# A change to a kernel

A Trainium2 kernel in raw Bass. Each change is traced through the code before it is run; then its result is given, and at the end why.

## The inputs

From the reference program:

~~~python
D_MODEL = 1024
BATCH = 1
SEQ = 512
DEPTH = 1
DEC_BATCH = 8
DEC_SEQ = 4
PAST_LEN = 256
PAGE_SIZE = 128
HEAD_DIM = 64
H_A = 6
H_B = 6
C_GROUPS = 4
C_GROUP_DIM = 64
W_A = H_A * HEAD_DIM
W_B = H_B * HEAD_DIM
W_C = C_GROUPS * C_GROUP_DIM
MIX_WIDTH = W_A + W_B + W_C
IN_WIDTH = 3 * W_A + 3 * W_B + 2 * W_C
MOBA_BLOCK = 256
MOBA_TOPK = 3
MOBA_QBLOCK = 64
SB_QBLOCK = 128
CHUNK = 128
D_FF = 4 * D_MODEL
DEEPNORM_ALPHA = (2 * DEPTH) ** 0.25
DEEPNORM_BETA = (8 * DEPTH) ** -0.25
LN_EPS = 1e-5
kernel_name = 'hymba_moba_stickbreak_gmlp_deepnorm_step'
_drawn_inputs = setup_inputs
def setup_inputs(seed: int = 0) -> dict:
    key = jax.random.key(seed)
    ks = jax.random.split(key, 24)
    n_pages = PAST_LEN // PAGE_SIZE
    n_used = DEC_BATCH * n_pages
    n_pool = n_used + n_used // 4
    f32 = jnp.float32
    nrm = lambda k, shape, s: jax.random.normal(k, shape, f32) * s
    cshape = (DEPTH, n_pool, PAGE_SIZE, H_A, HEAD_DIM)
    cshape_b = (DEPTH, n_pool, PAGE_SIZE, H_B, HEAD_DIM)
    page_table = jax.random.permutation(ks[6], n_pool)[:n_used].astype(jnp.int32).reshape(DEC_BATCH, n_pages)
    w_in = nrm(ks[7], (DEPTH, D_MODEL, IN_WIDTH), D_MODEL ** -0.5)
    col = jnp.arange(IN_WIDTH)
    is_value = ((col >= 2 * W_A) & (col < 3 * W_A)) | ((col >= 3 * W_A + 2 * W_B) & (col < 3 * W_A + 3 * W_B))
    w_in = w_in * jnp.where(is_value, DEEPNORM_BETA, 1.0).astype(f32)
    return {
        'x_prompt': nrm(ks[0], (BATCH, SEQ, D_MODEL), 1.0),
        'x_sample': nrm(ks[1], (DEC_BATCH, DEC_SEQ, D_MODEL), 1.0),
        'cache_k_a': nrm(ks[2], cshape, 1.0),
        'cache_v_a': nrm(ks[3], cshape, 1.0),
        'cache_k_b': nrm(ks[4], cshape_b, 1.0),
        'cache_v_b': nrm(ks[5], cshape_b, 1.0),
        'page_table': page_table,
        'ln_in_g': 1.0 + nrm(ks[8], (D_MODEL,), 0.02),
        'ln_in_b': nrm(ks[9], (D_MODEL,), 0.02),
        'w_in': w_in,
        'w_out': nrm(ks[10], (DEPTH, MIX_WIDTH, D_MODEL), MIX_WIDTH ** -0.5 * DEEPNORM_BETA),
        'w_spatial': nrm(ks[11], (DEPTH, C_GROUPS, CHUNK, CHUNK), CHUNK ** -0.5),
        'b_spatial': 1.0 + nrm(ks[12], (DEPTH, C_GROUPS, CHUNK), 0.1),
        'ln_c_g': 1.0 + nrm(ks[13], (DEPTH, C_GROUPS, C_GROUP_DIM), 0.02),
        'ln_c_b': nrm(ks[14], (DEPTH, C_GROUPS, C_GROUP_DIM), 0.02),
        'ln1_g': 1.0 + nrm(ks[15], (DEPTH, D_MODEL), 0.02),
        'ln1_b': nrm(ks[16], (DEPTH, D_MODEL), 0.02),
        'w_ff1': nrm(ks[17], (DEPTH, D_MODEL, D_FF), D_MODEL ** -0.5 * DEEPNORM_BETA),
        'w_ff2': nrm(ks[18], (DEPTH, D_FF, D_MODEL), D_FF ** -0.5 * DEEPNORM_BETA),
        'ln2_g': 1.0 + nrm(ks[19], (DEPTH, D_MODEL), 0.02),
        'ln2_b': nrm(ks[20], (DEPTH, D_MODEL), 0.02),
    }
def setup_inputs(seed=0):
    import zlib
    import numpy as np
    out = dict(_drawn_inputs(seed))
    spreads = {}
    factors = {'b_spatial': 2.86,
     'ln_c_b': 2.917,
     'ln1_g': 7.824,
     'ln1_b': 7.8,
     'ln2_g': 8.055,
     'ln2_b': 8.361}
    for name, (base, spread) in spreads.items():
        noise = np.random.default_rng([zlib.crc32(name.encode()), seed]).standard_normal(out[name].shape)
        drawn = base * np.exp(spread * noise) if base else spread * noise
        out[name] = __import__('jax').numpy.asarray(drawn.astype(out[name].dtype))
    for name, factor in factors.items():
        out[name] = (out[name] * factor).astype(out[name].dtype)
    return out
~~~

## The kernel

This version passes the check below. Parts that the changes do not touch are left out, as marked.

~~~python
from contextlib import ExitStack
import numpy as np
import concourse.bass as bass
from concourse import mybir
ALU = mybir.AluOpType
ACT = mybir.ActivationFunctionType
AX_X = mybir.AxisListType.X
F32 = mybir.dt.float32
F32R = mybir.dt.float32r
I32 = mybir.dt.int32
P = 128
D_MODEL = 1024
KT = D_MODEL // P
SEQ = 512
NB = 8
NQ = 4
NS = NB * NQ
T = SEQ + NS
HALF = T // 2
QT = SEQ // P
HD = 64
H = 6
PAIRS = H // 2
W_ATT = H * HD
GROUPS = 4
W_C = GROUPS * HD
PAST = 256
PAGE = 128
PAGES = PAST // PAGE
CHUNK = 128
# ... lines 31 to 36 left out
assert max(SEQ, PAST + NQ) <= 2 * MOBA_BLOCK and MOBA_TOPK >= 2
SLOPES = [0.25, 0.0625, 0.015625, 0.00390625, 0.5, 0.125]
NEG = -1e30
SK = PAST + NS
IN_UNITS = 22
OUT_UNITS = D_MODEL // P
FG = 4
NG = D_FF // (P * FG)
FF_UNITS = 2 * NG * FG
UNITS = IN_UNITS + OUT_UNITS + FF_UNITS
STAGE = 2
# ... lines 48 to 53 stand in the diff
    for name, cols in sizes:
        out[name] = (at, cols)
        at += cols
    return out, at
CONST, CONSTS = _pack(("ident", P), ("below_neg", P), ("upto", P), ("mean", P))
S_CONST, S_CONSTS = _pack(("s_bias", 2 * SK), ("s_neg", 2 * SK), ("s_head", W_ATT),
                          ("s_pick", 16), ("s_chunk", NS))
def hybrid_layer(nc, x_prompt, x_sample, weights, cache_k_a, cache_v_a, cache_k_b, cache_v_b,
# ... lines 62 to 67 left out
    x_rows = [x_prompt[0, t * P:(t + 1) * P, :] for t in range(QT)]
# ... lines 69 to 73 left out
    rows = [P] * QT + [NS]
    with ExitStack() as ctx:
        def sb(name, shape, dt=F32, to=None):
            return (to or ctx).enter_context(nc.sbuf_tensor(name, shape, dt))
        def sem(name):
            return ctx.enter_context(nc.semaphore(name))
        cst = sb("cst", [P, CONSTS])
        h_hi = sb("h_hi", [P, KT, T], F32R)
        h_lo = sb("h_lo", [P, KT, T], F32R)
        m_hi = sb("m_hi", [P, KT, T], F32R)
        m_lo = sb("m_lo", [P, KT, T], F32R)
        w_raw = sb("w_raw", [P, STAGE, KT * P])
        w_hi = sb("w_hi", [P, RING, KT * P], F32R)
# ... lines 87 to 92 stand in the diff
        id_r = sb("id_r", [P, P], F32R)
        below_r = sb("below_r", [P, P], F32R)
        early = ExitStack()
        s_cst = sb("s_cst", [P, S_CONSTS], to=early)
        sb_r = sb("sb_r", [P, 4, SK], F32R, to=early)
        k_t0 = sb("k_t0", [P, 2, PAGES, PAIRS, PAGE], to=early)
        ptab = sb("ptab", [1, NB * PAGES], I32, to=early)
        early.close()
        res = sb("res", [P, KT, T])
        ph = ExitStack()
        xin = sb("xin", [P, QT + 1, D_MODEL], to=ph)
        x_n = sb("x_n", [P, KT, T], to=ph)
# ... lines 105 to 108 left out
        x_rs = sb("x_rs", [P, QT + 1], to=ph)
        x_sh = sb("x_sh", [P, QT + 1], to=ph)
# ... lines 111 to 114 left out
        kv_new = [sb(f"kv_new{y}", [NS, 2, W_ATT], to=after_x) for y in range(2)]
# ... lines 116 to 139 left out
        v_pg = sb("v_pg", [P, 4, PAGES, W_ATT], to=sa)
        sw = [sb(f"sw{j}", [P, SK], to=sa) for j in range(2)]
        s_prob = sb("s_prob", [P, SK], to=sa)
        s_pt = sb("s_pt", [P, 3, P], to=sa)
        s_om = sb("s_om", [P, W_ATT], to=sa)
        s_st = sb("s_st", [P, 8], to=sa)
# ... lines 146 to 153 left out
        r_sum = sb("r_sum", [P, T], to=ff)
        sq_sum = sb("sq_sum", [P, T], to=ff)
# ... lines 156 to 158 left out
        wo_hi = sb("wo_hi", [P, OUT_UNITS - RING, KT * P], F32R, to=wo)
        wo_lo = sb("wo_lo", [P, OUT_UNITS - RING, KT * P], F32R, to=wo)
# ... lines 161 to 169 left out
        acc = ctx.enter_context(nc.psum_tensor("acc", [P, 4, 512], F32))
        s_bank = [ctx.enter_context(nc.psum_tensor(f"s_bank{j}", [P, 512], F32)) for j in range(2)]
        t_bank = ctx.enter_context(nc.psum_tensor("t_bank", [P, 512], F32))
        o_bank = ctx.enter_context(nc.psum_tensor("o_bank", [P, 512], F32))
        def c_(name, r=P, lo=0, hi=None):
            where, t = (CONST, cst) if name in CONST else (S_CONST, s_cst)
            at, n = where[name]
            return t[0:r, at + lo:at + (n if hi is None else hi)]
        def ident(r):
            return c_("ident", r, 0, r)
        x_loaded = [sem(f"x_loaded{t}") for t in range(QT + 1)]
        const_loaded = sem("const_loaded")
        x_rec, xn_even, xn_odd, hi_even, hi_odd, h_even, h_odd = (
            sem(n) for n in ("x_rec", "xn_even", "xn_odd", "hi_even", "hi_odd", "h_even", "h_odd"))
# ... lines 184 to 187 left out
        hi_done, lo_done = sem("hi_done"), sem("lo_done")
        half_done = sem("half_done")
        acc_act, acc_dve = sem("acc_act"), sem("acc_dve")
        x_stat, x_std, x_norm = sem("x_stat"), sem("x_std"), sem("x_norm")
# ... lines 192 to 202 left out
        o_ready, mhi_ready, m_ready = sem("o_ready"), sem("mhi_ready"), sem("m_ready")
        gelu_done, vt_ready, vt_read, v_chain, v_sq = sem("gelu_done"), sem("vt_ready"), sem("vt_read"), sem("v_chain"), sem("v_sq")
        mix_ready, mix_dve, mix_hi, mix_lo = sem("mix_ready"), sem("mix_dve"), sem("mix_hi"), sem("mix_lo")
# ... lines 206 to 212 left out
        st_pe, st_act, pv_pe, om_done, ot_pe, ot_hi, ot_lo = (sem(n) for n in ("st_pe", "st_act", "pv_pe", "om_done", "ot_pe", "ot_hi", "ot_lo"))
        r_ready, mean_pe, mean_sb, cent, sq_done, sq_pe, std_done, rstd_done = (sem(n) for n in ("r_ready", "mean_pe", "mean_sb", "cent", "sq_done", "sq_pe", "std_done", "rstd_done"))
        nrm, r_sums, sq_sums, h1_hi, h1_lo, res_a = (sem(n) for n in ("nrm", "r_sums", "sq_sums", "h1_hi", "h1_lo", "res_a"))
# ... lines 216 to 218 left out
        out_s = sem("out_s")
        d0, e4, y_rec = sem("d0"), sem("e4"), sem("y_rec")
        def x_rows_sb(t):
            return xin[0:rows[t], t, :]
# ... lines 223 to 228 stand in the diff
        def pt_bank(n):
            return t_bank[:, :] if n % 2 == 0 else acc[:, 2, :]
        def y_banks(t):
            return ((s_bank[0][:, :], s_bank[1][:, :]), (t_bank[:, :], o_bank[:, :]),
                    (acc[:, 0, :], acc[:, 1, :]), (acc[:, 2, :], acc[:, 3, :]))[t % 4]
        def keys_of(n):
            return k_t0[:, n % K_RING] if n % K_RING < 2 else k_t[:, n % K_RING - 2]
        def halves(hf):
            return slice(HALF * hf, HALF * (hf + 1))
# ... lines 238 to 241 left out
        MLP_TAIL = [("last", NG - 1)]
        UPS, DOWNS = FG, KT
        FF0 = IN_UNITS + OUT_UNITS
        def act_reads(n):
# ... lines 246 to 251 stand in the diff
            up = {"unit": FG, "tile": UPS, "act": UPS, "dve": UPS, "up": 1, "down": 0}
            down = {"unit": FG, "tile": DOWNS, "act": 0, "dve": 2 * DOWNS, "up": 0, "down": 1}
            before = [None]
            def run(c, segments):
# ... lines 256 to 260 left out
            c = run({"unit": FF0, "tile": FF0, "act": ACT0, "dve": DVE0, "up": 0, "down": 0}, MLP_HEAD)
            with eng.Fori(0, MLP_ROUNDS) as i:
                run({k: i * (2 * up[k] + 2 * down[k]) + c[k] for k in c}, MLP_BODY)
            run({k: c[k] + MLP_ROUNDS * (2 * up[k] + 2 * down[k]) for k in c}, MLP_TAIL)
# ... lines 265 to 274 stand in the diff
                    sp.wait_ge(lo_done, count)
                sp.dma_start(w_raw[:, slot, :], weights[u]).then_inc(w_loaded[slot], 16)
            def load_first(u):
                load_unit(u, u % STAGE, u - STAGE + 1 if u >= STAGE else None)
            def load_keys(n):
                y, b = divmod(n, NB)
                for pg in range(PAGES):
                    sp.dma_start(keys_of(n)[:, pg], key_pages[y][pages[PAGES * b + pg]]).then_inc(kp_loaded[n % K_RING], 16)
            for u in range(STAGE):
                load_first(u)
            sp.dma_start(cst[:, at + n:CONSTS], consts[:, at + n:CONSTS]).then_inc(const2_loaded, 16)
            sp.dma_start(dist[:, :], consts[:, CONSTS:CONSTS + SEQ]).then_inc(const2_loaded, 16)
            sp.dma_start(ptab[:, :], page_table.rearrange("(a b) p -> a (b p)", a=1)).then_inc(pt_loaded, 16)
            for u in range(STAGE, 8):
                load_first(u)
            sp.dma_start(s_cst[:, :], s_consts).then_inc(s_const_loaded, 16)
            sp.wait_ge(pt_loaded, 16)
# ... lines 292 to 297 left out
            sp.wait_ge(p_written, 8 * (2 * PAIRS - 1))
            sp.wait_ge(kv_t, 3 * (2 * PAIRS - 1))
            sp.wait_ge(z_copied, 2 * PAIRS - 1)
# ... lines 301 to 335 left out
            for t in range(QT + 1):
                dst = y_prompt[0, P * t:P * (t + 1), :] if t < QT else y_sample.rearrange("b t d -> (b t) d")
# ... lines 338 to 346 left out
        def _(pool):
# ... lines 348 to 397 left out
            for g in range(GROUPS):
                j, g2 = divmod(g, 2)
# ... lines 400 to 409 left out
            for u in range(IN_UNITS + RING, FF0):
                pool.wait_ge(hi_done, u + 1)
                pool.tensor_tensor(wo_lo[:, u - IN_UNITS - RING, :], w_raw[:, u % STAGE, :],
                                   wo_hi[:, u - IN_UNITS - RING, :].bitcast(F32), ALU.subtract).then_inc(lo_done, 1)
# ... lines 414 to 416 left out
            for k in range(KT):
                pool.tensor_scalar(res[:, k, :], res[:, k, :], lnp[:, 3, k:k + 1], ALPHA, ALU.add,
                                   ALU.mult).then_inc(res_a, 1)
# ... lines 420 to 428 left out
            for t in range(QT + 1):
                r = rows[t]
                pool.wait_ge(yt_read, 2 * t + 2)
                pool.tensor_tensor(y_n[0:r, t, 0:512], y_n[0:r, t, 0:512], ln2[0:r, 0, 0:512], ALU.mult).then_inc(y_g, 1)
                pool.wait_ge(y_g, t + 1)
                pool.tensor_tensor(y_n[0:r, t, 0:512], y_n[0:r, t, 0:512], ln2[0:r, 1, 0:512], ALU.add).then_inc(y_b, 1)
        @block.scalar
        def _(act):
            def hi_part(slot, stage, u, used, loaded):
                if used is not None:
                    act.wait_ge(half_done, used)
                act.wait_ge(w_loaded[stage], loaded)
                act.activation(w_hi[:, slot, :], w_raw[:, stage, :], ACT.Copy).then_inc(hi_done, 1)
# ... lines 442 to 459 stand in the diff
                for dst, src in zip((slice(0, SEQ), slice(SEQ, T)), xt_banks(k)):
                    act.activation(x_n[:, k, dst], src, ACT.Identity, bias=lnp[:, 1, k:k + 1],
                                   scale=lnp[:, 0, k:k + 1]).then_inc(xn_odd, 1)
                act.wait_ge(xn_odd, k + 1)
                act.activation(h_hi[:, k, :], x_n[:, k, :], ACT.Copy).then_inc(hi_odd, 1)
# ... lines 465 to 469 left out
            def read_half(u):
                i, j = divmod(u, 3)
                act.wait_ge(half_done, 2 * u + 1)
                src, scale = acc[:, 0, 0:HALF], 1.0
                if u >= 18:
                    act.activation(z_c[:, C_TILE[u - 18], 0:HALF], src, ACT.Copy).then_inc(acc_act, 1)
# ... lines 476 to 483 left out
                else:
                    act.activation(z_kv[i % 2][:, j - 1, 0:HALF], src, ACT.Copy).then_inc(acc_act, 1)
# ... lines 486 to 509 left out
            for n in range(ITEMS + 4):
# ... lines 511 to 513 left out
                if n < ITEMS and s < 2:
# ... lines 515 to 518 left out
                    dst = (k_tok, v_tok)[s][i % 2]
# ... lines 520 to 554 left out
            for j in range(2):
                act.activation(vt[:, 2 * j:2 * j + 2, :], acc[:, j, :], ACT.Copy).then_inc(vt_read, 1)
            act.wait_ge(vt_ready, 2)
            act.activation(vt[0:NS, QT, :], acc[0:NS, 0, 0:W_C], ACT.Copy).then_inc(vt_read, 1)
            act.wait_ge(acc_act, IN_UNITS)
            act.wait_ge(acc_dve, IN_UNITS)
# ... lines 561 to 565 left out
            act.activation(v_s[:, 2, :], v_s[:, 1, :], ACT.Sqrt, bias=eps[:, 0:1], scale=1.0 / HD).then_inc(v_sq, 1)
            for gi in range(1, 5):
                g = gi - 1
                y, grp = divmod(g, 2)
                if gi == 4:
                    act.wait_ge(v_chain, 8)
                    act.dma_start(v_c_sample.rearrange("l b t c -> (l b t) c"), vt[0:NS, QT, :]).then_inc(out_s, 16)
                    act.wait_ge(s_read, 6)
                    for yy in range(2):
                        for w in range(2):
                            act.dma_start(kv_sample[yy][w], kv_new[yy][:, w, :]).then_inc(out_s, 16)
                act.wait_ge(st_pe, g + 1)
                act.activation(s_pt[:, 0:2, :], o_bank[:, 0:2 * P], ACT.Copy).then_inc(st_act, 1)
                act.activation(s_pt[0:NS, 2, :], o_bank[0:NS, 2 * P:3 * P], ACT.Copy).then_inc(st_act, 1)
                if g < 3:
                    s_softmax(g + 1)
                if g == 2:
                    act.wait_ge(mix_dve, 4)
# ... lines 584 to 590 stand in the diff
            act.wait_ge(ot_lo, 4)
            act.wait_ge(mix_lo, 2)
            act.wait_ge(out_s, 16 * 5)
            for u in range(IN_UNITS + RING, FF0):
                act.wait_ge(w_loaded[u % STAGE], 16 * (u // STAGE + 1))
# ... lines 596 to 602 stand in the diff
            def mean_copy(hf):
                act.wait_ge(mean_pe, hf + 1)
                act.activation(mean_b[:, halves(hf)], s_bank[hf][:, 0:HALF], ACT.Copy).then_inc(mean_sb, 1)
            def squares(hf):
                for k in range(KT):
                    act.wait_ge(cent, KT * hf + k + 1)
                    if hf:
                        act.wait_ge(sq_sums, KT - 1)
                    act.activation(sq[:, k, :], res[:, k, halves(hf)], ACT.Square).then_inc(sq_done, 1)
            def std(hf):
                act.wait_ge(sq_pe, hf + 1)
                act.activation(sd_b[:, halves(hf)], (t_bank, o_bank)[hf][:, 0:HALF], ACT.Sqrt,
                               bias=eps[:, 0:1]).then_inc(std_done, 1)
            def affine(hf):
                for k in range(KT):
                    act.wait_ge(nrm, KT * hf + k + 1)
                    act.activation(h_hi[:, k, halves(hf)], res[:, k, halves(hf)], ACT.Identity,
                                   bias=lnp[:, 3, k:k + 1]).then_inc(h1_hi, 1)
# ... lines 621 to 628 left out
            def segment(kind, par, prev, c):
# ... lines 630 to 638 left out
                for j in range(FG):
# ... lines 640 to 650 left out
                    hi_part((FF0 + j) % RING, (FF0 + j) % STAGE, u + RING, c["tile"] * 2 + used,
                            c["unit"] * (16 // STAGE) + 16 * ((j + RING) // STAGE + 1))
            mlp(act, segment)
            for t in range(QT + 1):
                r = rows[t]
                act.wait_ge(y_c, 3 * (t + 1))
                act.activation(y_sd[0:r, t:t + 1], y_mv[0:r, t, 1:2], ACT.Sqrt, bias=eps[0:r, 0:1]).then_inc(y_std, 1)
                act.wait_ge(y_rec, 2 * (t + 1))
                for j in (1, 0):
                    act.activation(y_n[0:r, t, 512 * j:512 * (j + 1)], y_banks(t)[j][0:r, :], ACT.Identity,
# ... lines 661 to 683 stand in the diff
                dve.wait_ge(hi_odd, (k + 1) // 2)
                dve.tensor_tensor(h_lo[:, k, :], x_n[:, k, :], h_hi[:, k, :].bitcast(F32),
                                  ALU.subtract).then_inc(h_odd, 1)
            for k in range(0, KT, 2):
                dve.wait_ge(xt_ready, k + 1)
                for dst, src in zip((slice(0, SEQ), slice(SEQ, T)), xt_banks(k)):
                    dve.tensor_scalar(x_n[:, k, dst], src, lnp[:, 0, k:k + 1], lnp[:, 1, k:k + 1],
                                      ALU.mult, ALU.add).then_inc(xn_even, 1)
# ... lines 692 to 697 left out
            def read_half(u):
# ... lines 699 to 701 left out
                if u >= 18:
                    dve.tensor_copy(z_c[:, C_TILE[u - 18], HALF:T], src).then_inc(acc_dve, 1)
# ... lines 704 to 706 left out
                if j == 0:
# ... lines 708 to 710 left out
                    op.then_inc(acc_dve, 1)
# ... lines 712 to 789 left out
            dve.tensor_reduce(v_s[:, 1, :], vall, AX_X, ALU.add).then_inc(v_chain, 1)
# ... lines 791 to 793 left out
            dve.tensor_tensor(vg, vg, bc(3), ALU.mult).then_inc(v_chain, 1)
            tmp = vsq[:, :, :].rearrange("p t c -> p (t c)")
            def mix(j, cols, src, at, parts, width):
                done = 2 * (j + (2 if at >= 2 * SEQ else 0))
                n = parts * width
                tj = tmp[:, at:at + n].rearrange("p (c t) -> p c t", t=width)
                row = bsp[:, j, 0:width].rearrange("p (o t) -> p o t", o=1).to_broadcast([P, parts, width])
                dve.tensor_tensor(tj, src.rearrange("p (c t) -> p c t", t=width), row, ALU.add).then_inc(mix_dve, 1)
                dve.wait_ge(mix_dve, done + 1)
                dve.tensor_tensor(z_c[:, j, cols], z_c[:, j, cols], tmp[:, at:at + n], ALU.mult).then_inc(mix_dve, 1)
            def mix_rest(count, cols):
                dve.wait_ge(mix_hi, count)
                dve.tensor_tensor(m_lo[:, 6:8, cols], z_c[:, 0:2, cols], m_hi[:, 6:8, cols].bitcast(F32),
                                  ALU.subtract).then_inc(mix_lo, 1)
            for gi in range(1, 5):
                g = gi - 1
                y, grp = divmod(g, 2)
                if g == 0:
                    s_scale(0)
                    s_max(1)
                if g < 3:
                    s_scale(g + 1)
                if g == 2:
# ... lines 817 to 827 stand in the diff
                    for j, op in enumerate((ALU.mult, ALU.add)):
                        dve.wait_ge(v_chain, 6 + j)
                        row = lnc[:, j, :].rearrange("p (o c) -> p o c", o=1).to_broadcast([P, QT + 1, W_C])
                        dve.tensor_tensor(vt[:, :, :], vt[:, :, :], row, op).then_inc(v_chain, 1)
                if gi == 2:
                    dve.wait_ge(gelu_done, 2)
                    for j in range(2):
                        dve.wait_ge(mix_ready, j + 1)
                        mix(j, slice(0, SEQ), acc[:, j, :], SEQ * j, QT, CHUNK)
# ... lines 837 to 843 stand in the diff
                dve.wait_ge(mean_sb, hf + 1)
                for k in ks:
                    dve.tensor_tensor(res[:, k, halves(hf)], res[:, k, halves(hf)], mean_b[:, halves(hf)],
                                      ALU.subtract).then_inc(cent, 1)
            def normed(hf, k):
                dve.scalar_tensor_tensor(res[:, k, halves(hf)], res[:, k, halves(hf)], lnp[:, 2, k:k + 1],
                                         rstd_b[:, halves(hf)], ALU.mult, ALU.mult).then_inc(nrm, 1)
            def h1_rest(hf, k):
                dve.wait_ge(h1_hi, KT * hf + k + 1)
                dve.scalar_tensor_tensor(h_lo[:, k, halves(hf)], res[:, k, halves(hf)], lnp[:, 3, k:k + 1],
                                         h_hi[:, k, halves(hf)].bitcast(F32), ALU.add, ALU.subtract).then_inc(h1_lo, 1)
            def res_part(hf):
                return lambda k: res[:, k, halves(hf)]
            def sq_part(k):
                return sq[:, k, :]
            def add_up(total, part, hf, k, counter):
                if k == 0:
                    return
                if k > 1:
                    dve.wait_ge(counter, (KT - 1) * hf + k - 1)
                first = part(0) if k == 1 else total[:, halves(hf)]
# ... lines 865 to 894 stand in the diff
                if k < KT:
                    centre(1, range(k, k + 1))
                if k >= 2:
                    dve.wait_ge(sq_done, KT + k - 1)
                    add_up(sq_sum, sq_part, 1, k - 2, sq_sums)
            dve.wait_ge(std_done, 2)
            dve.reciprocal(rstd_b[:, halves(1)], sd_b[:, halves(1)]).then_inc(rstd_done, 1)
# ... lines 902 to 907 left out
            def up_tile(j, par, cols, sq_sem, sq_count, hi_sem, hi_count):
                dve.tensor_tensor(hid[:, j % 2, cols], relu[:, j, cols], relu[:, j, cols], ALU.mult).then_inc(sq_sem, 1)
                dve.wait_ge(sq_sem, sq_count)
                dve.tensor_copy(m_hi[:, FG * par + j, cols], hid[:, j % 2, cols]).then_inc(hi_sem, 1)
# ... lines 912 to 935 left out
            def segment(kind, par, prev, c):
# ... lines 937 to 950 left out
                elif kind == "up":
                    for j in range(UPS):
                        done = c["up"] * FG + (j + 1)
# ... lines 954 to 959 left out
                elif kind == "down":
                    for m in range(DOWNS):
                        for hf in range(2):
# ... lines 963 to 965 left out
                            dve.tensor_tensor(res[:, m, halves(hf)], res[:, m, halves(hf)],
                                              acc[:, 2 * (m % 2) + hf, 0:HALF], ALU.add).then_inc(acc_dve, 1)
                else:
                    for q in range(2 * DOWNS):
                        hf, m = divmod(q, DOWNS)
                        dve.wait_ge(half_done, c["tile"] * 2 + q + 1)
                        dve.tensor_tensor(res[:, m, halves(hf)], res[:, m, halves(hf)],
                                          acc[:, q % 4, 0:HALF], ALU.add).then_inc(acc_dve, 1)
# ... lines 974 to 991 left out
        def _(pe):
            def turn_x(k):
                if k >= 2:
                    pe.wait_ge((xn_even, xn_odd)[k % 2], 2 * (k // 2))
# ... lines 996 to 1005 stand in the diff
                turn_x(k)
            def product(wh, wl, slot, cols, hi, lo, ks, out, hf, part=slice(None)):
                work = [(k, pas) for k in range(len(ks)) for pas in range(3)]
                for k, pas in work[part]:
                    w = (wh, wh, wl)[pas]
                    x = (hi, lo, hi)[pas]
                    last = k == len(ks) - 1 and pas == 2
                    mm = pe.matmul(out, w[:, slot, cols(k)], x[:, ks[k], halves(hf)],
                                   start=(k == 0 and pas == 0), stop=last)
                    if last:
                        mm.then_inc(half_done, 1)
            def cols(k):
                return slice(P * k, P * (k + 1))
            def in_unit(u, c):
                if c == 0:
                    pe.wait_ge(lo_done, u + 1)
                    if u:
                        pe.wait_ge(acc_act, u)
                if c == 4 and u:
                    pe.wait_ge(acc_dve, u)
# ... lines 1026 to 1051 left out
            def turn_probs(n):
# ... lines 1053 to 1056 left out
                for kb in range(t + 1):
                    mm = pe.transpose(pt_bank(n)[:, P * kb:P * (kb + 1)], prob[:, n % 3, P * kb:P * (kb + 1)], ident(P))
                mm.then_inc(pt_ready, 1)
            def values(n):
# ... lines 1061 to 1066 left out
                for kb in range(t + 1):
                    for hh in range(2):
                        r = slice(HD * hh, HD * (hh + 1))
                        mm = pe.matmul(o_bank[r, P * t:P * (t + 1)], v_tok[i % 2][:, kb, r],
                                       prob_t[hh][:, t * (t + 1) // 2 + kb, :], start=(kb == 0), stop=(kb == t))
                mm.then_inc(o_ready, 1)
            def turn_kv(i, s):
# ... lines 1074 to 1081 left out
                if s < 2:
                    for t in range(QT):
                        mm = pe.transpose(acc[:, 3, P * t:P * (t + 1)], src[:, s, P * t:P * (t + 1)], ident(P))
                else:
                    for w in range(2):
                        mm = pe.transpose(acc[0:NS, 3, P * w:P * (w + 1)], src[:, w, SEQ:T], ident(P))
                mm.then_inc(kv_t, 1)
            fill = [(u, c) for u in range(3, IN_UNITS) for c in range(8)]
            for n in range(ITEMS + 4):
                i, s = divmod(n, 8)
                if n < ITEMS:
                    if s == 0:
                        pe.wait_ge(acc_act, 3 * i + 2)
                        pe.wait_ge(acc_dve, 3 * i + 2)
# ... lines 1096 to 1101 left out
                    in_unit(*uc)
                if n >= 4 and n % 2 == 0:
                    values(n - 3)
                if n < ITEMS and s < 3:
# ... lines 1106 to 1111 stand in the diff
            pe.wait_ge(acc_dve, IN_UNITS)
            for t in range(QT):
                for ct in range(2):
                    mm = pe.transpose(acc[:, t // 2, W_C * (t % 2) + P * ct:W_C * (t % 2) + P * (ct + 1)],
                                      z_c[:, 2 + ct, P * t:P * (t + 1)], ident(P))
            mm.then_inc(vt_ready, 1)
            def s_scores(gi):
                y, grp = divmod(gi, 2)
# ... lines 1120 to 1126 left out
                pe.matmul(t_bank[:, 0:SK], id_r[:, :], sb_r[:, gi, :], start=True, stop=False)
                for new in range(2):
                    for p in range(PAIRS):
                        for b4 in range(4):
                            out = t_bank[32 * b4:32 * (b4 + 1), PAST:SK] if new else t_bank[32 * b4:32 * (b4 + 1), 0:PAST]
                            keys = k_new[y][:, p, :] if new else keys_of(4 * gi + b4)[:, :, p, :]
                            mm = pe.matmul(out, qbd[y][:, 4 * grp + b4, p, :], keys, start=False,
                                           stop=(new == 1 and p == PAIRS - 1), tile_position=(0, 32 * b4))
                mm.then_inc(sc_pe, 1)
            def turn_s_probs(g):
                pe.wait_ge(sp_written, g + 1)
# ... lines 1138 to 1144 stand in the diff
            def s_values(g):
                y = g // 2
                pe.wait_ge(st_act, 2 * (g + 1))
                if g:
                    pe.wait_ge(om_done, g)
                for pg in range(PAGES + 1):
                    for b4 in range(4):
                        if pg == 0:
# ... lines 1153 to 1168 stand in the diff
                pe.wait_ge(v_chain, 8)
                pe.wait_ge(vt_read, 3)
                pe.wait_ge(wsp_ready, 2 * GROUPS)
                for j in range(2):
                    for ch in range(QT):
                        for g2 in range(2):
                            g = 2 * j + g2
                            mm = pe.matmul(acc[HD * g2:HD * (g2 + 1), j, CHUNK * ch:CHUNK * (ch + 1)],
# ... lines 1177 to 1237 stand in the diff
                        acc[:, 2 * (j % 2) + hf, 0:HALF], hf, part)
            def down_half(j, mj, par, out, hf):
                product(w_hi, w_lo, (FF0 + j) % RING, lambda f: slice(2 * P * f + P * mj, 2 * P * f + P * (mj + 1)),
                        m_hi, m_lo, [FG * par + f for f in range(FG)], out, hf)
            def segment(kind, par, prev, c):
                first = (0, 2) if prev == "down" else (1, 1)
                if kind == "up" and prev is None:
                    for hf in range(2):
                        for j in range(UPS):
# ... lines 1247 to 1253 stand in the diff
                                for kk in range(KT):
                                    pe.wait_ge(h1_lo, KT * hf + kk + 1)
                                    up_half(j, hf, slice(3 * kk, 3 * kk + 3))
                                    if hf == 0 and kk == 5:
                                        mean_step(1)
                            elif hf == 0 and j == 2:
                                up_half(j, hf, slice(0, 18))
                                var_step(1)
                                up_half(j, hf, slice(18, 24))
                            else:
                                up_half(j, hf)
                elif kind == "up":
                    for j in range(UPS):
                        pe.wait_ge(lo_done, c["unit"] + (j + 1))
                        a, d = (j - 1, j - 1) if j else (-first[0], -first[1])
                        pe.wait_ge(acc_act, c["act"] + a)
                        pe.wait_ge(acc_dve, c["dve"] + d)
                        for hf in range(2):
                            up_half(j, hf)
                elif kind == "down":
                    pe.wait_ge(hid_lo, (c["down"] + 1) * FG)
                    for j in range(FG):
                        pe.wait_ge(lo_done, c["unit"] + (j + 1))
                        for mj in range(2):
# ... lines 1278 to 1280 left out
                            pe.wait_ge(acc_dve, c["dve"] + d)
# ... lines 1282 to 1293 left out
            def turn_stream(t):
# ... lines 1295 to 1301 left out
                for m in range(KT):
                    mm = pe.transpose(y_banks(t)[m // 4][0:r, P * (m % 4):P * (m % 4 + 1)],
# ... lines 1304 to 1341 left out
def split_units(w_in, w_out, w_ff1, w_ff2):
# ... lines 1343 to 1352 left out
    def down(g):
        rows = w_ff2[P * FG * g:P * FG * (g + 1)]
# ... lines 1355 to 1399 left out
~~~

## The check

Each version is built for the chip and then run in the instruction-level simulator with its race detector on. The run must end, and the outputs must be finite and agree with the reference within bounds. A version can fail by a data race, a semaphore race, a deadlock, NaN or inf, wrong values, a read of memory that it has not written, or a refusal by the build. The simulator fills memory that was never written with NaN and refuses most reads of bytes that still belong to an earlier tile.

## Change 1, to the kernel above

~~~diff
--- before.py
+++ after.py
@@ -48,6 +48,7 @@
 RING = 4
 ITEMS = 2 * PAIRS * QT * 2
 K_RING = 7
+X_ORDER = (QT, *range(QT))
 C_TILE = (2, 3, 0, 1)
 def _pack(*sizes):
     at, out = 0, {}
@@ -87,6 +88,7 @@
         w_lo = sb("w_lo", [P, RING, KT * P], F32R)
         lnp = sb("lnp", [P, 4, KT])
         eps = sb("eps", [P, 1])
+        warm = sb("warm", [P, 1])
         qbd = [sb(f"qbd{y}", [P, NB, PAIRS, 32]) for y in range(2)]
         dist_r = sb("dist_r", [P, SEQ], F32R)
         sid_r = sb("sid_r", [P, H, P], F32R)
@@ -223,6 +225,8 @@
         def xt_banks(k):
             a, b = ((acc[:, 2, :], acc[:, 3, :]), (t_bank[:, :], o_bank[:, :]))[k % 2]
             return a[:, 0:SEQ], b[:, 0:NS]
+        def out_bank(q):
+            return acc[:, (q + 2) % 4, 0:HALF]
         def item(n):
             i, s = divmod(n, 8)
             return i, s, s // 2, s % 2, P * (s // 2 + 1)
@@ -246,6 +250,8 @@
             return min(n, IN_UNITS)
         def dve_reads(n):
             return min(n, IN_UNITS) + 2 * max(0, n - IN_UNITS)
+        OUT_ORDER = [(0, m) for m in range(RING)] + [(1, 0)] + [(0, m) for m in range(RING, KT)] \
+            + [(1, m) for m in range(1, KT)]
         ACT0, DVE0 = act_reads(FF0), dve_reads(FF0)
         DVE_END = DVE0 + NG * (UPS + 2 * DOWNS)
         def mlp(eng, segment):
@@ -265,10 +271,11 @@
         @block.sync
         def _(sp):
             at, n = CONST["ident"]
-            sp.dma_start(x_rows_sb(0), x_rows[0]).then_inc(x_loaded[0], 16)
+            for t in X_ORDER[:2]:
+                sp.dma_start(x_rows_sb(t), x_rows[t]).then_inc(x_loaded[t], 16)
             sp.dma_start(cst[:, at:at + n], consts[:, at:at + n]).then_inc(const_loaded, 16)
             sp.dma_start(lnp[:, :, :], ln_cols).then_inc(const_loaded, 16)
-            for t in range(1, QT + 1):
+            for t in X_ORDER[2:]:
                 sp.dma_start(x_rows_sb(t), x_rows[t]).then_inc(x_loaded[t], 16)
             def load_unit(u, slot, count):
                 if count is not None:
@@ -442,18 +449,21 @@
             def hi_unit(u):
                 hi_part(u % RING, u % STAGE, u, 2 * (u - RING + 1) if u >= RING else None, 16 * (u // STAGE + 1))
             act.wait_ge(init, 1)
-            for t in range(QT + 2):
-                if t <= QT:
+            act.activation(warm[:, :], eps[:, :], ACT.Sqrt)
+            for o in range(QT + 2):
+                if o <= QT:
+                    t = X_ORDER[o]
                     r = rows[t]
-                    act.wait_ge(x_stat, 3 * (t + 1))
+                    act.wait_ge(x_stat, 3 * (o + 1))
                     act.activation(x_sd[0:r, t:t + 1], x_mv[0:r, t, 1:2], ACT.Sqrt, bias=eps[0:r, 0:1]).then_inc(x_std, 1)
-                if t == QT:
+                if o == QT:
                     hi_unit(0)
-                if t:
-                    r = rows[t - 1]
-                    act.wait_ge(x_rec, 2 * t)
-                    act.activation(xin[0:r, t - 1, :], xin[0:r, t - 1, :], ACT.Identity, bias=x_sh[0:r, t - 1:t],
-                                   scale=x_rs[0:r, t - 1:t]).then_inc(x_norm, 1)
+                if o:
+                    t = X_ORDER[o - 1]
+                    r = rows[t]
+                    act.wait_ge(x_rec, 2 * o)
+                    act.activation(xin[0:r, t, :], xin[0:r, t, :], ACT.Identity, bias=x_sh[0:r, t:t + 1],
+                                   scale=x_rs[0:r, t:t + 1]).then_inc(x_norm, 1)
             act.wait_ge(const_loaded, 32)
             for k in range(1, KT, 2):
                 act.wait_ge(xt_ready, k + 1)
@@ -584,7 +594,7 @@
                     act.activation(m_hi[:, 6:8, 0:SEQ], z_c[:, 0:2, 0:SEQ], ACT.Copy).then_inc(mix_hi, 1)
                 act.wait_ge(ot_pe, g + 1)
                 act.activation(m_hi[:, 3 * y:3 * y + 3, SEQ + 16 * grp:SEQ + 16 * (grp + 1)],
-                               o_bank[:, 0:48].rearrange("p (t c) -> p t c", c=16), ACT.Copy).then_inc(ot_hi, 1)
+                               s_bank[1][:, 0:48].rearrange("p (t c) -> p t c", c=16), ACT.Copy).then_inc(ot_hi, 1)
                 if gi == 3:
                     act.wait_ge(mix_dve, 8)
                     act.activation(m_hi[:, 6:8, SEQ:T], z_c[:, 0:2, SEQ:T], ACT.Copy).then_inc(mix_hi, 1)
@@ -596,7 +606,7 @@
                 act.activation(wo_hi[:, u - IN_UNITS - RING, :], w_raw[:, u % STAGE, :], ACT.Copy).then_inc(hi_done, 1)
             def hi_ff(j):
                 u = FF0 + j
-                hi_part(u % RING, u % STAGE, u, 2 * IN_UNITS + KT + j + 1, 16 * (u // STAGE + 1))
+                hi_part(u % RING, u % STAGE, u, 2 * IN_UNITS + OUT_ORDER.index((1, j)) + 1, 16 * (u // STAGE + 1))
             def relu_half(j, c):
                 act.wait_ge(half_done, 2 * c["tile"] + j + 1)
                 act.activation(relu[:, j, 0:HALF], acc[:, 2 * (j % 2), 0:HALF], ACT.Relu).then_inc(acc_act, 1)
@@ -661,23 +671,24 @@
                                    bias=y_sh[0:r, t:t + 1], scale=y_rs[0:r, t:t + 1]).then_inc(yt_read, 1)
         @block.vector
         def _(dve):
-            def x_scale(t):
+            def x_scale(o):
+                t = X_ORDER[o]
                 r = rows[t]
-                dve.wait_ge(x_std, t + 1)
+                dve.wait_ge(x_std, o + 1)
                 dve.reciprocal(x_rs[0:r, t:t + 1], x_sd[0:r, t:t + 1]).then_inc(x_rec, 1)
-                dve.wait_ge(x_rec, 2 * t + 1)
+                dve.wait_ge(x_rec, 2 * o + 1)
                 dve.scalar_tensor_tensor(x_sh[0:r, t:t + 1], x_mv[0:r, t, 0:1], -1.0, x_rs[0:r, t:t + 1],
                                          ALU.mult, ALU.mult).then_inc(x_rec, 1)
-            for t in range(QT + 1):
+            for o, t in enumerate(X_ORDER):
                 r = rows[t]
                 dve.wait_ge(x_loaded[t], 16)
                 for j in range(2):
                     dve.bn_stats(x_st[0:r, t, 6 * j:6 * j + 6],
                                  xin[0:r, t, 512 * j:512 * (j + 1)]).then_inc(x_stat, 1)
-                dve.wait_ge(x_stat, 3 * t + 2)
+                dve.wait_ge(x_stat, 3 * o + 2)
                 dve.bn_aggr(x_mv[0:r, t, :], x_st[0:r, t, :]).then_inc(x_stat, 1)
-                if t:
-                    x_scale(t - 1)
+                if o:
+                    x_scale(o - 1)
             x_scale(QT)
             dve.wait_ge(const_loaded, 32)
             def x_odd(k):
@@ -817,11 +828,11 @@
                     mix_rest(1, slice(0, SEQ))
                 dve.wait_ge(pv_pe, g + 1)
                 dve.wait_ge(s_scaled, g + 1)
-                dve.scalar_tensor_tensor(s_om[:, :], acc[:, 2, 0:W_ATT], s_st[:, 4 * g + 3:4 * g + 4] if y == 0 else 1.0,
+                dve.scalar_tensor_tensor(s_om[:, :], s_bank[0][:, 0:W_ATT], s_st[:, 4 * g + 3:4 * g + 4] if y == 0 else 1.0,
                                          c_("s_head"), ALU.mult, ALU.mult).then_inc(om_done, 1)
                 dve.wait_ge(ot_hi, g + 1)
                 dst = slice(SEQ + 16 * grp, SEQ + 16 * (grp + 1))
-                dve.tensor_tensor(m_lo[:, 3 * y:3 * y + 3, dst], o_bank[:, 0:48].rearrange("p (t c) -> p t c", c=16),
+                dve.tensor_tensor(m_lo[:, 3 * y:3 * y + 3, dst], s_bank[1][:, 0:48].rearrange("p (t c) -> p t c", c=16),
                                   m_hi[:, 3 * y:3 * y + 3, dst].bitcast(F32), ALU.subtract).then_inc(ot_lo, 1)
                 if gi == 1:
                     dve.wait_ge(g_loaded, 16 * (3 + GROUPS + NB))
@@ -837,7 +848,7 @@
                 if gi == 3:
                     dve.wait_ge(mix_ready, 3)
                     for j in range(2):
-                        mix(j, slice(SEQ, T), acc[:, 0, NS * j:NS * (j + 1)], 2 * SEQ + NS * j, NB, NQ)
+                        mix(j, slice(SEQ, T), s_bank[1][:, 64 + NS * j:64 + NS * (j + 1)], 2 * SEQ + NS * j, NB, NQ)
                 if gi == 3:
                     mix_rest(2, slice(SEQ, T))
             def centre(hf, ks):
@@ -865,30 +876,29 @@
                 dve.tensor_tensor(total[:, halves(hf)], first, part(k), ALU.add).then_inc(counter, 1)
             dve.wait_ge(out_s, 16 * 5)
             dve.wait_ge(ot_lo, 4)
-            for q in range(2 * KT):
-                hf, m = divmod(q, KT)
+            for q, (hf, m) in enumerate(OUT_ORDER):
                 if hf == 0:
                     dve.tensor_tensor(res[:, m, :], h_hi[:, m, :].bitcast(F32), h_lo[:, m, :].bitcast(F32),
                                       ALU.add).then_inc(stream, 1)
                     dve.wait_ge(stream, m + 1)
                 dve.wait_ge(half_done, 2 * IN_UNITS + q + 1)
                 dve.scalar_tensor_tensor(res[:, m, halves(hf)], res[:, m, halves(hf)], ALPHA,
-                                         acc[:, q % 4, 0:HALF], ALU.mult, ALU.add).then_inc(acc_dve, 1)
+                                         out_bank(q), ALU.mult, ALU.add).then_inc(acc_dve, 1)
                 dve.wait_ge(acc_dve, IN_UNITS + q + 1)
                 add_up(r_sum, res_part(hf), hf, m, r_sums)
-                if q == KT:
+                if q == KT + 1:
                     centre(0, range(KT))
-                if q == KT + 1:
+                if q == KT + 2:
                     for k in range(KT):
                         dve.wait_ge(sq_done, k + 1)
                         add_up(sq_sum, sq_part, 0, k, sq_sums)
-                if q == KT + 3:
+                if q == KT + 4:
                     dve.wait_ge(std_done, 1)
                     dve.reciprocal(rstd_b[:, halves(0)], sd_b[:, halves(0)]).then_inc(rstd_done, 1)
                     dve.wait_ge(rstd_done, 1)
                     for k in range(KT):
                         normed(0, k)
-                if q == KT + 5:
+                if q == KT + 6:
                     for k in range(KT):
                         h1_rest(0, k)
             for k in range(KT + 2):
@@ -996,10 +1006,8 @@
                 main, rest = xt_banks(k)
                 for t in range(QT):
                     if k == 0:
-                        pe.wait_ge(x_norm, t + 1)
+                        pe.wait_ge(x_norm, X_ORDER.index(t) + 1)
                     pe.transpose(main[:, P * t:P * (t + 1)], xin[:, t, P * k:P * (k + 1)], ident(P))
-                if k == 0:
-                    pe.wait_ge(x_norm, QT + 1)
                 pe.transpose(rest, xin[0:NS, QT, P * k:P * (k + 1)], ident(NS)).then_inc(xt_ready, 1)
             pe.wait_ge(const_loaded, 32)
             for k in range(6):
@@ -1106,6 +1114,24 @@
                     turn_kv(i, s)
                 for uc in fill[3 * n + 2:3 * n + 3]:
                     in_unit(*uc)
+            def out_half(q, ks=range(KT)):
+                hf, m = OUT_ORDER[q]
+                if ks[0] == 0:
+                    pe.wait_ge(lo_done, IN_UNITS + m + 1)
+                    if q >= 4:
+                        pe.wait_ge(acc_dve, IN_UNITS + q - 3)
+                wh, wl, slot = (w_hi, w_lo, (IN_UNITS + m) % RING) if m < RING else (wo_hi, wo_lo, m - RING)
+                product(wh, wl, slot, cols, m_hi, m_lo, range(KT), out_bank(q), hf,
+                        slice(3 * ks[0], 3 * (ks[-1] + 1)))
+            def over_partitions(hf, bank, total, ready, done):
+                pe.wait_ge(ready, (KT - 1) * (hf + 1))
+                pe.matmul(bank[:, 0:HALF], c_("mean"), total[:, halves(hf)], start=True, stop=True).then_inc(done, 1)
+            def mean_step(hf):
+                over_partitions(hf, s_bank[hf], r_sum, r_sums, mean_pe)
+            def var_step(hf):
+                over_partitions(hf, (t_bank, o_bank)[hf], sq_sum, sq_sums, sq_pe)
+            pe.wait_ge(m_ready, 5)
+            out_half(0, range(0, 3))
             pe.wait_ge(m_ready, 6)
             pe.wait_ge(gelu_done, 1)
             pe.wait_ge(acc_act, IN_UNITS)
@@ -1138,7 +1164,7 @@
                 if g >= 2:
                     pe.wait_ge(s_scaled, g + 1)
                 if g:
-                    pe.wait_ge(ot_lo, g)
+                    pe.wait_ge(st_act, 2 * g)
                 pe.transpose(o_bank[:, 0:P], s_prob[:, 0:P], ident(P))
                 pe.transpose(o_bank[:, P:2 * P], s_prob[:, P:2 * P], ident(P))
                 pe.transpose(o_bank[0:NS, 2 * P:3 * P], s_prob[:, 2 * P:SK], ident(P)).then_inc(st_pe, 1)
@@ -1153,16 +1179,18 @@
                             pe.wait_ge(vp_loaded[b4], 16 * PAGES * (g + 1))
                         r = slice(32 * b4, 32 * (b4 + 1))
                         if pg < PAGES:
-                            pe.matmul(acc[r, 2, 0:W_ATT], s_pt[:, pg, r], v_pg[:, b4, pg, :], start=(pg == 0),
+                            pe.matmul(s_bank[0][r, 0:W_ATT], s_pt[:, pg, r], v_pg[:, b4, pg, :], start=(pg == 0),
                                       stop=False, tile_position=(0, 32 * b4))
                         else:
-                            mm = pe.matmul(acc[r, 2, 0:W_ATT], s_pt[0:NS, 2, r], kv_new[y][:, 1, :], start=False,
+                            mm = pe.matmul(s_bank[0][r, 0:W_ATT], s_pt[0:NS, 2, r], kv_new[y][:, 1, :], start=False,
                                            stop=True, tile_position=(0, 32 * b4))
                 mm.then_inc(pv_pe, 1)
             def s_pick(g):
                 pe.wait_ge(om_done, g + 1)
+                if g:
+                    pe.wait_ge(ot_lo, g)
                 for p in range(PAIRS):
-                    mm = pe.matmul(o_bank[:, 16 * p:16 * (p + 1)], s_om[:, P * p:P * (p + 1)], c_("s_pick"),
+                    mm = pe.matmul(s_bank[1][:, 16 * p:16 * (p + 1)], s_om[:, P * p:P * (p + 1)], c_("s_pick"),
                                    start=True, stop=True)
                 mm.then_inc(ot_pe, 1)
             def mix_rows():
@@ -1177,61 +1205,49 @@
                                            vt[:, ch, HD * g:HD * (g + 1)], wsp[:, g, :], start=True, stop=True)
                     mm.then_inc(mix_ready, 1)
             def mix_samples():
-                pe.wait_ge(mix_dve, 4)
+                pe.wait_ge(vt_read, 3)
                 for j in range(2):
                     for g2 in range(2):
                         g = 2 * j + g2
-                        mm = pe.matmul(acc[HD * g2:HD * (g2 + 1), 0, NS * j:NS * (j + 1)],
+                        mm = pe.matmul(s_bank[1][HD * g2:HD * (g2 + 1), 64 + NS * j:64 + NS * (j + 1)],
                                        vt[0:NS, QT, HD * g:HD * (g + 1)], wbd[:, g, :], start=True, stop=True)
                 mm.then_inc(mix_ready, 1)
+            out_half(0, range(3, 6))
             pe.wait_ge(vt_read, 1)
             for ct in range(2):
                 mm = pe.transpose(acc[0:NS, 0, P * ct:P * (ct + 1)], z_c[:, 2 + ct, SEQ:T], ident(P))
             mm.then_inc(vt_ready, 1)
             s_scores(0)
+            out_half(1, range(0, 4))
+            turn_s_probs(0)
+            out_half(1, range(4, 6))
             for g in range(3):
-                turn_s_probs(g)
                 s_scores(g + 1)
                 s_values(g)
                 if g == 1:
                     mix_rows()
+                if g == 2:
+                    pe.wait_ge(mix_lo, 1)
+                    out_half(0, range(6, KT))
+                turn_s_probs(g + 1)
                 s_pick(g)
-                if g == 2:
-                    mix_samples()
-            K_ORDER = (0, 1, 2, 6, 7, 3, 4, 5)
-            EARLY = 3 * K_ORDER.index(3)
-            def out_half(q, part=slice(None)):
-                hf, m = divmod(q, KT)
-                if not part.start:
-                    pe.wait_ge(lo_done, IN_UNITS + m + 1)
-                    if q >= 4:
-                        pe.wait_ge(acc_dve, IN_UNITS + q - 3)
-                wh, wl, slot = (w_hi, w_lo, (IN_UNITS + m) % RING) if m < RING else (wo_hi, wo_lo, m - RING)
-                product(wh, wl, slot, lambda k: cols(K_ORDER[k]), m_hi, m_lo, K_ORDER, acc[:, q % 4, 0:HALF], hf, part)
-            def over_partitions(hf, bank, total, ready, done):
-                pe.wait_ge(ready, (KT - 1) * (hf + 1))
-                pe.matmul(bank[:, 0:HALF], c_("mean"), total[:, halves(hf)], start=True, stop=True).then_inc(done, 1)
-            def mean_step(hf):
-                over_partitions(hf, s_bank[hf], r_sum, r_sums, mean_pe)
-            def var_step(hf):
-                over_partitions(hf, (t_bank, o_bank)[hf], sq_sum, sq_sums, sq_pe)
-            turn_s_probs(3)
-            pe.wait_ge(mix_lo, 2)
-            out_half(0, slice(None, EARLY))
+            mix_samples()
+            out_half(1, range(6, KT))
+            pe.wait_ge(mix_dve, 4)
+            out_half(2)
             s_values(3)
-            out_half(1, slice(None, EARLY))
+            out_half(3)
             s_pick(3)
             pe.wait_ge(ot_lo, 4)
-            out_half(0, slice(EARLY, 3 * KT))
-            out_half(1, slice(EARLY, 3 * KT))
-            for q in range(2, 2 * KT):
-                if q == KT + 3:
-                    out_half(q, slice(0, 12))
+            pe.wait_ge(mix_lo, 2)
+            for q in range(4, 2 * KT):
+                if q == KT + 4:
+                    out_half(q, range(0, 4))
                     var_step(0)
-                    out_half(q, slice(12, 3 * KT))
+                    out_half(q, range(4, KT))
                 else:
                     out_half(q)
-                if q == KT:
+                if q == KT + 1:
                     mean_step(0)
             def up_half(j, hf, part=slice(None)):
                 product(w_hi, w_lo, (FF0 + j) % RING, cols, h_hi, h_lo, range(KT),
@@ -1247,7 +1263,7 @@
                             if hf == 0:
                                 pe.wait_ge(lo_done, c["unit"] + j + 1)
                             if j < 2:
-                                pe.wait_ge(acc_dve, c["dve"] - (3 - 2 * j - hf))
+                                pe.wait_ge(acc_dve, c["dve"] - (1 if j + hf == 0 else 0))
                             else:
                                 pe.wait_ge(*((acc_act, c["act"] + j - 1) if hf == 0 else (acc_dve, c["dve"] + j - 1)))
                             if j == 0:
~~~

### Trace

1. Hunks in order.
- `X_ORDER = (4,0,1,2,3)`; new SBUF `warm` [128,1] fp32.
- `out_bank(q)` = `acc[:, (q+2)%4, 0:272]`.
- `OUT_ORDER` = (0,0..3), (1,0), (0,4..7), (1,1..7).
- SP loads x tiles 4, 0, constants, then 1, 2, 3.
- ACT: Sqrt into `warm`; `x_stat`, `x_std`, `x_rec`, `x_norm` counted by position `o`.
- ACT/DVE read picked values from `s_bank[1][:,0:48]`, `s_om` from `s_bank[0]`, the sample mix from `s_bank[1][:,64:128]`.
- `hi_ff` waits on a new `half_done` count.
- DVE output loop follows `OUT_ORDER`; LayerNorm steps move one `q` later.
- PE: new `x_norm` waits; `out_half` split into k ranges and started early; `turn_s_probs` waits `st_act`; `s_pick` waits `ot_lo`; `mix_samples` waits `vt_read` instead of `mix_dve`; tail reordered; first MLP `acc_dve` wait changed.

2. Input order. For o=0, t=4: DVE waits `x_loaded[4]`, `x_stat` reaches 3, ACT waits 3. ACT normalises `X_ORDER[o-1]` after `x_rec >= 2*o`; at o=5 that is tile 3, `x_rec` 10, from `x_scale(4)`. PE waits `x_norm >= X_ORDER.index(t)+1`: 2, 3, 4, 5. Tile 4 is increment 1, so the wait for 2 covers the removed `QT + 1` wait. The counts agree.

3. `warm`. It reads `eps` after `act.wait_ge(init, 1)`, which is also the only printed guard of the next Sqrt's `eps` bias, and nothing reads `warm`. It passes no `bias`; the printed lines do not show how the builder supplies one. The 4 bytes need no space sum.

4. Early output tiles. `out_half(0, range(0,3))` writes `acc[:,2]` after `lo_done >= 23` and `m_ready >= 5`. Bank 2 is `pt_bank(n)` for odd n; `values` for the last item precedes it on PE, and its waits are left out. `out_half(1)` writes `acc[:,3]`, last used by `turn_kv`, after `m_ready >= 6`. The lines that raise `m_ready` are left out. Between the pieces of these open groups, the printed matmuls go to `acc` 0/1, `t_bank`, `o_bank` and `s_bank`, so no `start=True` clears bank 2 or 3. `half_done` rises in order q=0,1,2,3 to 45..48, matching `2*IN_UNITS + q + 1`. Half 0 covers columns 0:272, prompt only; `m_hi[:,6:8]` and `m_lo` there are covered by `mix_lo >= 1`.

5. Can the loop lock? PE at g=2 waits `mix_lo >= 1`. DVE raises it in `mix_rest(1, ...)` at g=2 before `pv_pe >= 3`, needing `mix_hi` 1 from ACT, which needs `mix_dve >= 4`, done at gi=2 after `mix_ready` from `mix_rows` at PE g=1. DVE reaches that after `ot_hi >= 2`, from `s_pick(1)`, which precedes. `turn_s_probs(g+1)` now precedes `s_pick(g)`; it needs `s_softmax(g+1)`, issued on ACT before its `ot_pe` wait, and, for g+1 >= 2, `s_scale(g+1)`, issued on DVE before `pv_pe`. No cycle appears.

6. `o_bank` and `s_bank[0]`. `turn_s_probs(g)` waits `st_act >= 2g`, both ACT copies of group g-1, the only remaining readers there. `s_values(g)` waits `om_done >= g` before rewriting `s_bank[0]`. `out_half(2)` writes `acc[:,0]` after `mix_dve >= 4`, which also covers `acc[:,1]` for q=3. These close.

7. `s_bank[1]` at g=2. Can `mix_samples` write this bank while other engines read it? PE order is `turn_s_probs(3)`, `s_pick(2)`, `mix_samples()`.
- `s_pick(2)` waits `om_done >= 3` and `ot_lo >= 2`, writes `s_bank[1][:, 0:48]` on all 128 partitions, and raises `ot_pe` to 3.
- ACT: `act.wait_ge(ot_pe, g + 1)`, then reads `s_bank[1][:, 0:48]`, raising `ot_hi` to 3.
- DVE: `dve.wait_ge(ot_hi, g + 1)`, then reads the same columns, raising `ot_lo` to 3.
- `mix_samples` is printed whole between its `def` and its increment: its one wait is `pe.wait_ge(vt_read, 3)`, met long before in `mix_rows`. Its four matmuls write `s_bank[1][0:64 or 64:128, 64:128]`, all four quadrants.

Nothing on PE between `s_pick(2)` and these matmuls waits for `ot_hi >= 3` or `ot_lo >= 3`. ACT's copy does not wait on `mix_ready` either. The bytes are disjoint, 0:192 against 256:512, but the tensor is [128,512] fp32, one 2 KiB bank. The Trainium skill, "PSUM — Partial Sum Buffer", states that two engines on one bank and quadrant collide even at different addresses, and that guards go by bank. ACT's read and PE's writes are both released by the end of `s_pick(2)`, so they are unordered on every schedule: a bank conflict.

8. The same bank afterwards. DVE's sample `mix` reads `s_bank[1][:, 64:128]` after `mix_ready >= 3`, and ACT's g=2 copy is finished by then through `ot_hi >= 3`. `s_pick(3)` waits `om_done >= 4`, which DVE raises after those reads in its queue; the same page states the VectorE queue is strict FIFO. The removed `mix_dve >= 4` wait protected `acc[:,0]` and reappears before `out_half(2)`; it gave no guard that would apply to the new bank.

9. Output loop. q=4 is (1,0), bank 2, waiting `acc_dve >= 23`, DVE's read of q=0, behind `ot_lo >= 4` and `mix_lo >= 2`. q=15 uses bank 1 and waits 34, the read of q=11. `add_up` skips k=0, so `r_sums` counts 1..7 for half 0 (ending at q=8) and 8..14 for half 1. PE runs `mean_step(0)` after q=9; DVE centres at q=9. `var_step(0)` splits q=12 and DVE takes the reciprocal after q=12. `res[:,0,:]` is built at q=0, before (1,0) uses it. Consistent.

10. `hi_ff(j)` waits `half_done` 49, 54, 55, 56 for j=0..3. `FF0` = 30, so slot (30+j)%4 equals (22+j)%4, last read by tile (1,j) at q=4, 9, 10, 11. Tile (0,j) is earlier, so the slot is free.

11. First MLP tiles. `DVE0` = 38. Banks for q=12..15 are 2, 3, 0, 1, read at counts 35..38. j=0, hf=0 writes bank 0 and waits 37; the other three wait 38, enough for banks 1, 2, 3.

12. Weighing. The reordered counts, the open accumulation groups and the deadlock check close on printed lines, apart from left-out lines such as the `m_ready` and `values` waits in step 4 and the waits inside `s_softmax` and `s_scale` in step 5. The fault in step 7 lacks any ordering on any schedule: PE writes `s_bank[1]` in `mix_samples` while ACT and then DVE read the picks of group 2 from that bank. The forecast is a data race reported as a PSUM bank conflict there; a pass would need the detector to judge by bytes only.

Verdict before the run: it fails with a data race (chance of passing: 17 in 100).

### Result

The version failed with a data race.

~~~text
PsumBankConflict: PSUM bank conflict (core 0): Activation READ(s_bank1) and the earlier PE WRITE(s_bank1) both use PSUM bank 5, partitions 0-31, and nothing orders them: the earlier instruction is PE instruction #1720 and engine Activation is only synchronized with PE instructions through #1717.
Prior Instruction I-5343 :  PE Matmult out=[dt.float32@s_bank1_set+96:[[512, 64], [1, 32]]] in=[dt.float32@wbd_set+64:[[128, 32], [1, 32]], dt.float32@vt_set+1152:[[1280, 32], [1, 64]]] start_tensor_calc=True stop_tensor_calc=True tile_size=(32, 64) tile_position=(0, 0) 
Current Instruction I-1487 : ACT Activation wait:S[ot_pe]>=3 out=[dt.float32r@m_hi_set+2144:[[4352, 128], [544, 3], [1, 16]]] in=[dt.float32@s_bank1_set:[[512, 128], [1, 48]], 0, 1, 0] func=ActivationFunctionType.Copy  update:S[ot_hi]++1
~~~

## Trying a fix

Step 7 found this: PE #1720 is a `mix_samples` matmul into `s_bank[1]` at column 64, and the Activation read is the `ot_pe >= 3` copy of columns 0:48. PE must wait for `ot_lo >= 3` first, which covers the ACT read and the DVE read after it.

~~~diff
--- before.py
+++ after.py
@@ -1206,4 +1206,5 @@
                     mm.then_inc(mix_ready, 1)
             def mix_samples():
+                pe.wait_ge(ot_lo, 3)
                 pe.wait_ge(vt_read, 3)
                 for j in range(2):
~~~

DVE raises `ot_lo` to 3 after `ot_hi >= 3` and before it waits for `mix_ready >= 3`, while ACT waits for `mix_dve >= 8` only after its copy, so the new wait closes both reads without a cycle. `s_pick(3)` stays behind the sample mix through `om_done >= 4`. The remaining risk is a second fault in the tail: `out_half(2)` now needs `lo_done` 25 before `s_values(3)` and `out_half(3)` needs 26 after it, and the lines that raise those counts are partly left out. Chance of passing: 85 in 100.

The patched version passed the check.

The run confirms the order closes the conflict without a deadlock in the simulator; it was not run on a chip. The patch cures the fault, giving up the overlap of the `mix_samples` matmuls, and the PE work queued behind them, with the group 2 reads. One slip in the cause: "at column 64" is the block's start; the message's `s_bank1_set+96` is column 96, the j=1, g2=0 matmul.

## Why change 1 failed

The deciding rule is that two engines on one PSUM bank and quadrant must be ordered, even at disjoint columns; the message and the Trainium skill, "PSUM — Partial Sum Buffer", agree on it. Before the change the picks were in `o_bank` and the sample mix in `acc[:, 0]`, so they never shared a bank. By that page a chip is harmed too when the accesses overlap in time: status 1004 and mostly wrong reads (not run).

The trace in hindsight. The forecast was right, and step 7 decided it.

Step 8 rested on queue order for DVE's reads of columns 64:128. The printed closure is `dve.wait_ge(mix_dve, done + 1)`, at 5 and 7, ahead of `om_done` 4, and the patched version passes with it.

Steps 3, 4 and 5 rested on left-out lines or builder behaviour (the bias for `warm`, `m_ready`, the `values` waits, `s_softmax`, `s_scale`). The patched version keeps those lines, which settles them for the simulator alone. The message settles step 12's doubt: the detector judges by bank.

To carry over. When a change moves two PSUM results into different columns of one bank, list every writer and reader of that bank and check that any two accesses by different engines to one quadrant of it are ordered, by a wait or by a chain of waits. A wait carried over from the old bank may order nothing in the new one.
